# A change to a kernel

A Trainium2 kernel in Tile. Each change is traced through the code before it is run; then its result is given, and at the end why.

## The inputs

From the reference program:

~~~python
D_MODEL = 1024
BATCH = 1
SEQ = 256
DEPTH = 1
GLA_HEADS = 4
GLA_DK = D_MODEL // 2
GLA_DV = D_MODEL
GLA_DKH = GLA_DK // GLA_HEADS
GLA_DVH = GLA_DV // GLA_HEADS
GATE_RANK = 16
GATE_TAU = 16.0
CHUNK = 64
CONV_DIM = D_MODEL
CONV_WIDTH = 3
IN_SIZES = (GLA_DK, GLA_DK, GLA_DV, GATE_RANK, GLA_DV, CONV_DIM, CONV_DIM, CONV_DIM, D_MODEL, D_MODEL)
IN_COLS = sum(IN_SIZES)
IN_SPLITS = tuple(int(s) for s in np.cumsum(IN_SIZES)[:-1])
N_GROUPS = 8
EXPERTS_PER_GROUP = 8
N_EXPERTS = N_GROUPS * EXPERTS_PER_GROUP
TOP_K = 2
D_EXPERT = D_MODEL // 2
MOE_BLOCK = 256
EPS = 1e-6
kernel_name = "hybrid_gla_shortconv_hiermoe_adaln"
_drawn_inputs = setup_inputs
def setup_inputs(seed: int = 0) -> dict:
    key = jax.random.key(seed)
    ks = jax.random.split(key, 24)
    D, L = D_MODEL, DEPTH
    def nrm(k, shape, scale):
        return jax.random.normal(k, shape, jnp.float32) * scale
    return {
        "x": nrm(ks[0], (BATCH, SEQ, D), 1.0),
        "c": nrm(ks[1], (BATCH, D), 1.0),
        "mod_w": nrm(ks[2], (L, D, 6 * D), 0.5 * D ** -0.5),
        "mod_b": nrm(ks[3], (L, 6 * D), 0.02),
        "norm1_g": 1.0 + nrm(ks[4], (L, D), 0.02),
        "w_in": nrm(ks[5], (L, D, IN_COLS), D ** -0.5),
        "gate_w2": nrm(ks[6], (L, GATE_RANK, GLA_DK), GATE_RANK ** -0.5),
        "gate_b": nrm(ks[7], (L, GLA_DK), 0.1),
        "gla_norm_g": 1.0 + nrm(ks[8], (L, GLA_DV), 0.02),
        "conv_w": nrm(ks[9], (L, CONV_WIDTH, CONV_DIM), CONV_WIDTH ** -0.5),
        "w_gla_out": nrm(ks[10], (L, GLA_DV, D), GLA_DV ** -0.5),
        "w_conv_out": nrm(ks[11], (L, CONV_DIM, D), CONV_DIM ** -0.5),
        "w_out": nrm(ks[12], (L, D, D), D ** -0.5),
        "norm2_g": 1.0 + nrm(ks[13], (L, D), 0.02),
        "router_group_w": nrm(ks[14], (L, D, N_GROUPS), D ** -0.5),
        "router_group_b": nrm(ks[15], (L, N_GROUPS), 0.01),
        "router_expert_w": nrm(ks[16], (L, D, N_EXPERTS), D ** -0.5),
        "router_expert_b": nrm(ks[17], (L, N_EXPERTS), 0.01),
        "expert_w1": nrm(ks[18], (L, N_EXPERTS, D, D_EXPERT), D ** -0.5),
        "expert_w3": nrm(ks[19], (L, N_EXPERTS, D, D_EXPERT), D ** -0.5),
        "expert_w2": nrm(ks[20], (L, N_EXPERTS, D_EXPERT, D), D_EXPERT ** -0.5),
        "final_norm_g": 1.0 + nrm(ks[21], (D,), 0.02),
    }
def setup_inputs(seed=0):
    import zlib
    import numpy as np
    out = dict(_drawn_inputs(seed))
    spreads = {}
    factors = {'norm1_g': 5.977,
     'gate_w2': 3.72,
     'gate_b': 8.0,
     'gla_norm_g': 64.0,
     'norm2_g': 24.999,
     'router_group_b': 64.0,
     'router_expert_b': 64.0,
     'final_norm_g': 7.704}
    for name, (base, spread) in spreads.items():
        noise = np.random.default_rng([zlib.crc32(name.encode()), seed]).standard_normal(out[name].shape)
        drawn = base * np.exp(spread * noise) if base else spread * noise
        out[name] = __import__('jax').numpy.asarray(drawn.astype(out[name].dtype))
    for name, factor in factors.items():
        out[name] = (out[name] * factor).astype(out[name].dtype)
    return out
~~~

## The kernel

This version passes the check below. Parts that the changes do not touch are left out, as marked.

~~~python
from contextlib import ExitStack
import concourse.bass as bass
import concourse.tile as tile
from concourse import mybir
from concourse._compat import with_exitstack
F32 = mybir.dt.float32
F32R = mybir.dt.float32r
BF = mybir.dt.bfloat16
I32 = mybir.dt.int32
U32 = mybir.dt.uint32
AF = mybir.ActivationFunctionType
OP = mybir.AluOpType
AX = mybir.AxisListType
D = 1024
KT = 8
TOK = 256
TT = 2
H = 4
NE = 64
CAP = 32
EPG = 4
NGRP = NE // EPG
NU = 12
NOV = 15
# ... lines 25 to 30 stand in the diff
LA = 5
SPLIT = ("T6", "T7", "T3")
EPS = 1e-6
CB, CN1, CN2, CGG, CCW, CGB, NCOL = 0, 48, 56, 64, 72, 96, 100
class Stream:
    def __init__(self, nc, pool, ring, blocks, units):
        self.nc, self.pool, self.ring, self.blocks, self.units = nc, pool, ring, blocks, units
        self.nb, self.at, self.last = 0, {}, {}
        self.tiles, self.tags, self.n = {}, {}, 0
    def bfree(self, i):
        if self.nb < len(self.blocks):
            key, src = self.blocks[self.nb]
            self.nb += 1
# ... lines 44 to 61 left out
    def free(self, tag):
        if self.n == len(self.units):
            return
        key, pieces = self.units[self.n]
        self.n += 1
        t = self.slot(tag)
        self.tiles[key], self.tags[key] = t, tag
        for dst, src in pieces:
            self.nc.sync.dma_start(dst(t), src)
    def done(self, key, keep=False):
        tag = self.tags.pop(key)
        del self.tiles[key]
        if not keep:
            self.free(tag)
        return tag
@with_exitstack
def trunk_kernel(ctx: ExitStack, tc: tile.TileContext, xT: bass.AP, c: bass.AP, modw: bass.AP,
                 cols: bass.AP, win: bass.AP, wgd: bass.AP, gw2: bass.AP, wr: bass.AP,
                 rb: bass.AP, fg: bass.AP, ew: bass.AP, out: bass.AP):
    nc = tc.nc
    V, S, T, G = nc.vector, nc.scalar, nc.tensor, nc.gpsimd
    sm = ctx.enter_context(tc.tile_pool(name="sm", bufs=1))
    big = ctx.enter_context(tc.tile_pool(name="big", bufs=1))
    pm = ctx.enter_context(tc.tile_pool(name="pm", bufs=1, space=bass.MemoryType.PSUM))
    pz_cm = tc.tile_pool(name="pz", bufs=1, space=bass.MemoryType.PSUM)
    pz = pz_cm.__enter__()
    ctx.enter_context(tc.manual_schedule())
    rot = {"m": 0, "z": 0}
    mring = [0, 1, 2, 3]
    def mt(*shape):
        i = mring[rot["m"] % len(mring)]
        rot["m"] += 1
        return pm.tile([128, *(shape or (512,))], F32, name="m", tag=f"M{i}")
    def zt(*shape):
        i = rot["z"] % 4
        rot["z"] += 1
        return pz.tile([128, *(shape or (2, TOK))], F32, name="z", tag=f"Z{i}")
    def bcast_rows(ap, n):
# ... lines 100 to 112 stand in the diff
    for n, b in enumerate(MODS):
        mod_at.setdefault(b, []).append((4 + n // 4, n % 4))
    blocks = []
# ... lines 116 to 123 stand in the diff
        for m, i in mod_at.get(j - LA, ()):
            blocks.append((("m", m, i), modw[m, :, 1024 * i:1024 * i + 1024]))
    units = []
    last = NGRP - 1
    for g in range(NGRP):
        for u in range(NU):
            if g < last or u < KT:
                units.append((("e", g, u), [(lambda t: t, ew[g, u])]))
                continue
            c0, cw, fs = LASTW[u - KT]
            pieces = []
            for n, f in enumerate(fs):
                src = ew[g, KT + f].rearrange("p (j d) -> p j d", j=EPG)[:, :, c0:c0 + cw]
# ... lines 137 to 139 left out
    ring = big.tile([128, NB, 1024], F32, name="ring", tag="R")
    st = Stream(nc, big, ring, blocks, units)
    def unit(*u):
        return st.tiles[u].rearrange("p (b k) -> p b k", b=4)
    xt = big.tile([128, 4, 1024], F32, name="xt", tag="T5")
    cB, scr = xt[:, 2], xt[:, 3]
# ... lines 146 to 154 stand in the diff
    wgt = e11[:, 1024:1280].rearrange("p (k r) -> p k r", k=KT)
    gw2t = e11[:, 1536:2048]
    gdt = e11[:, 2048:2304]
    jp = e11[:, 2304:2432].bitcast(I32)
    gt2 = sm.tile([128, 1024], F32, name="gt")
    wrt = gt2[:, 0:576].rearrange("p (k e) -> p k e", k=KT)
    rbt = gt2[:, 576:648]
# ... lines 162 to 169 stand in the diff
    ident = sm.tile([128, 128], F32, name="ident")
    V.tensor_scalar(ident, jp, 0.0, None, op0=OP.is_equal)
    cmask = sm.tile([128, 128], I32, name="cmask")
    V.tensor_scalar(cmask, jp, 0.0, None, op0=OP.is_ge)
# ... lines 174 to 181 stand in the diff
    G.iota(iog, pattern=[[128, NGRP + 4]], base=0, channel_multiplier=0,
           allow_small_or_imprecise_dtypes=True)
    G.memset(smask, 1.0)
    G.memset(smask.rearrange("p (c t) -> p c t", t=64)[:, :, 0:1], 0.0)
    P1 = sm.tile([128, 2, TT, 128], F32, name="P1")
    G.memset(P1, 0.0)
    for h in range(H):
        G.memset(P1[32 * h:32 * h + 1, h // 2, h % 2], 1.0)
    scr2 = sm.tile([128, 256], F32, name="scr2")
    modc = sm.tile([128, 48], F32, name="modc")
    dum = sm.tile([128, 1], F32, name="dum")
    def mod_blk(i, b):
        V.scalar_tensor_tensor(scr, st.block("m", i, b), 1.0, cB, op0=OP.mult, op1=OP.mult,
                               accum_out=modc[:, 4 * i + b:4 * i + b + 1])
        st.bdone("m", i, b)
    def mod_add(i):
        s = slice(4 * i, 4 * i + 4)
        V.tensor_add(modc[:, s], modc[:, s], colt[:, CB + 4 * i:CB + 4 * i + 4])
    t8 = big.tile([128, 2, 2048], F32, name="t8", tag="T8")
    xnt, hf = (t8[:, i].rearrange("p (k t) -> p k t", k=KT) for i in range(2))
    A1 = sm.tile([128, KT], F32, name="A1")
    hhl = big.tile([128, 2, KT, TOK], F32R, name="hhl", tag="T4")
    hl = (hhl[:, 0], hhl[:, 1])
# ... lines 205 to 211 stand in the diff
            mod_blk(2 * i, b)
            mod_blk(2 * i + 1, b)
        S.activation(A1[:, k:k + 1], modc[:, 8 * i + b:8 * i + b + 1], AF.Identity,
                     scale=colt[:, CN1 + k:CN1 + k + 1], bias=b1[:, k:k + 1])
        sh = modc[:, 8 * i + 4 + b:8 * i + 5 + b]
        S.activation(sh, sh, AF.Identity, bias=colt[:, CB + 8 * i + 4 + b:CB + 8 * i + 5 + b])
        S.activation(hf[:, k], xnt[:, k], AF.Identity, scale=A1[:, k:k + 1], bias=sh)
        S.copy(hl[0][:, k], hf[:, k])
    def h_lo(k):
        V.tensor_sub(hl[1][:, k], hf[:, k], hl[0][:, k].bitcast(F32))
    for i in range(2):
        ps = mt()
        T.matmul(ps, onesf[0:1, :], crow[:, 512 * i:512 * i + 512], start=True, stop=True)
        S.activation(cB[:, 512 * i:512 * i + 512], ps, AF.Silu)
# ... lines 226 to 251 stand in the diff
        return p % 3 if p <= XS else (p - XS - 1) % 2
    def sp(b):
        return spt[sp_slot(b)][:, b % 2]
    def split_h(b):
        if b >= len(items):
            return
        kind, n, i = items[b]
        S.copy(sp(b)[:, 0], st.block("w", n, i))
    def split_l(b):
        if b >= len(items):
            return
        kind, n, i = items[b]
        t = sp(b)
        V.tensor_sub(t[:, 1], st.block("w", n, i), t[:, 0].bitcast(F32))
        st.bdone("w", n, i)
    PASSES = ((0, 0), (0, 1), (1, 0))
    def mm_blk(b, ps, rhs, k0=0, k1=KT, clear=True):
        t = sp(b).rearrange("p s (k m) -> p s k m", k=KT)
        for k in range(k0, k1):
# ... lines 271 to 284 stand in the diff
            for n, (ws, rs) in enumerate(PASSES):
                for hh in range(2):
                    T.matmul(pv[tt][hh], hl[rs][:, kk, 128 * tt:128 * tt + 128],
                             t[:, ws, 512 * hh:512 * hh + 512],
# ... lines 289 to 304 stand in the diff
    def late_loads():
        S.dma_start(wrt, wr)
        S.dma_start(rbt, bcast_rows(rb, 72))
    L = {}
    t9 = big.tile([128, 4, 1024], F32, name="t9", tag="T9")
    gb = big.tile([128, 4, H, TOK], F32, name="gb", tag="T10")
    la, bb, eb, enb = (t9[:, i].rearrange("p (h t) -> p h t", h=H) for i in range(4))
    L["sr"], L["osq"] = (t9[:, 2 * i:2 * i + 2].rearrange("p a (k t) -> p (a k) t", t=TOK) for i in range(2))
    L["v"] = t8[:, 0].rearrange("p (t d) -> p t d", t=2)
    L["o"] = hf
    ekb, qt, kt_, ks = (gb[:, i] for i in range(4))
    decay = sm.tile([128, H, 4], F32, name="decay")
    b4 = bb.rearrange("p h (c t) -> p (h c) t", t=64)
    def gate0():
        ps = zt(512)
        for k in range(KT):
            j = k % 4
            T.matmul(ps[32 * j:32 * j + 32, :TOK], wgt[:, k], hf[:, k], start=(k < 4), stop=(k >= 4))
        L["pg"] = ps
    def gate0b():
        S.copy(gdt, L["pg"][:, :TOK])
    def gate1(i):
        ps = zt()
        for j in range(2):
            h = 2 * i + j
            T.matmul(ps[:, j], gw2t[:, 128 * h:128 * h + 128], gdt, start=True, stop=True)
        L["pg", i] = ps
    def gate_abs():
        for h in range(H):
            S.activation(bb[:, h], L["pg", h // 2][:, h % 2], AF.Abs, bias=colt[:, CGB + h:CGB + h + 1])
    def gate_min():
        for h in range(H):
            S.activation(la[:, h], L["pg", h // 2][:, h % 2], AF.Relu, bias=ngb[:, h:h + 1], scale=-1.0)
    def gate2():
        S.activation(bb, bb, AF.Exp, scale=-1.0)
    def gate3():
        S.activation(bb, bb, AF.Ln, bias=onec)
    def gate4():
        V.tensor_add(la, la, bb)
        V.tensor_tensor_scan(fl(bb), smask, fl(la), 0.0, op0=OP.mult, op1=OP.add)
    def gate5():
        S.activation(eb, bb, AF.Exp, scale=-1.0 / 16)
    def gate6():
        V.tensor_sub(ekb.rearrange("p h (c t) -> p (h c) t", t=64),
                     b4[:, :, 63:64].to_broadcast([128, 16, 64]), b4)
    def gate7():
        V.tensor_copy(decay, eb.rearrange("p h (c t) -> p h c t", t=64)[:, :, :, 63])
    def gate8():
        S.activation(enb, bb, AF.Exp, scale=1.0 / 16)
        S.activation(ekb, ekb, AF.Exp, scale=-1.0 / 16)
    def gla_setup():
        g2 = big.tile([128, 4, 1024], F32, name="gc", tag="T11")
        L["kst"] = g2[:, 0].rearrange("p (t d) -> p t d", t=2)
        L["at"] = g2[:, 1].rearrange("p (t h i) -> p t h i", t=2, h=H)
        for ch, i in ((1, 2), (2, 3), (3, 0)):
            L["S", ch] = g2[:, i].rearrange("p (h d) -> p h d", h=H)
        G.memset(g2[:, 1], 0.0)
    def gla_kst():
        L["pk"] = []
        for tt in range(TT):
            ps = mt(H, 128)
            for h in range(H):
                T.transpose(ps[:, h], ks[:, h, 128 * tt:128 * tt + 128], ident)
            L["pk"].append(ps)
    def gla_kst2():
        for tt in range(TT):
            S.copy(L["kst"][:, tt], fl(L["pk"][tt]))
    def gla_attn():
        L["pa"] = []
        for tt in range(TT):
            s = slice(128 * tt, 128 * tt + 128)
            ps = mt(H, 128)
            for h in range(H):
                T.matmul(ps[:, h], kt_[:, h, s], qt[:, h, s], start=True, stop=True)
            L["pa"].append(ps)
    def gla_attn2(tt):
        V.copy_predicated(L["at"][:, tt], cmask[:, None, :].to_broadcast([128, H, 128]), L["pa"][tt])
    def gla_state(*chs):
        for ch in chs:
            L["ps", ch] = [mt(2, 256) for _ in range(2)]
        for h in range(H):
            for ch in chs:
                tt, r = ch // 2, slice(64 * (ch % 2), 64 * (ch % 2) + 64)
                T.matmul(L["ps", ch][h // 2][:, h % 2], L["kst"][r, tt, 128 * h:128 * h + 128],
                         L["v"][r, tt, 256 * h:256 * h + 256], start=True, stop=True)
    def gla_state2(ch):
        new = L["S", ch + 1]
        for h in range(H):
            if ch == 0:
                S.copy(new[:, h], L["ps", ch][h // 2][:, h % 2])
            else:
                V.scalar_tensor_tensor(new[:, h], L["S", ch][:, h], decay[:, h, ch:ch + 1],
                                       L["ps", ch][h // 2][:, h % 2], op0=OP.mult, op1=OP.add)
    def gla_o(h):
        ps = mt(2, TOK)
        vt = L["v"]
        for a in range(2):
            f = 256 * h + 128 * a
            for tt in range(TT):
                s = slice(128 * tt, 128 * tt + 128)
                T.matmul(ps[:, a, s], vt[:, tt, f:f + 128], L["at"][:, tt, h],
                         start=(a == 0 and tt == 0), stop=False, skip_group_check=True)
            for ch in range(1, 4):
                s = slice(64 * ch, 64 * ch + 64)
                T.matmul(ps[:, a, s], L["S", ch][:, h, 128 * a:128 * a + 128], qt[:, h, s],
                         start=False, stop=(a == 1 and ch == 3), skip_group_check=True)
        L["po", h] = ps
    def gla_o2(h):
        S.copy(L["o"][:, 2 * h:2 * h + 2], L["po", h])
        S.activation(L["osq"][:, 2 * h:2 * h + 2], L["po", h], AF.Square)
    def gla_ss():
        ps = mt()
        for a in range(2):
            for h in range(H):
                T.matmul(ps[32 * h:32 * h + 32, :TOK], onesf[:, :32], L["osq"][:, 2 * h + a],
                         start=(a == 0), stop=(a == 1))
        L["pr"] = ps
    def gla_ss2():
        S.activation(scr2, L["pr"][:, :TOK], AF.Sqrt, bias=epsc, scale=1.0 / 256)
    def gla_ss3():
        V.reciprocal(scr2, scr2)
    def gla_ss4():
        L["rso"] = []
        for h in range(H):
            if h % 2 == 0:
                L["rso"].append(mt(2, TOK))
            T.matmul(L["rso"][h // 2][:, h % 2], P1[:, h // 2, h % 2], scr2, start=True, stop=True)
    def o_norm(h):
        oT = L["o"]
        o = oT[:, 2 * h:2 * h + 2]
        V.tensor_mul(o, o, L["rso"][h // 2][:, h % 2:h % 2 + 1].to_broadcast([128, 2, TOK]))
        for k in (2 * h, 2 * h + 1):
            V.scalar_tensor_tensor(oT[:, k], oT[:, k], colt[:, CGG + k:CGG + k + 1], L["sr"][:, k],
                                   op0=OP.mult, op1=OP.mult)
    def put_h(dst, x, s):
        S.copy(dst[:, 0, s], x)
    def put_l(dst, x, s):
        V.tensor_sub(dst[:, 1, s], x, dst[:, 0, s].bitcast(F32))
    def o_split(h, f):
        if f is put_h and h == 0:
            L["ohl"] = big.tile([128, 2, KT, TOK], F32R, name="ohl", tag="T10")
        f(L["ohl"], L["o"][:, 2 * h:2 * h + 2], slice(2 * h, 2 * h + 2))
    def conv_tap0(s):
        for k in range(s.start, s.stop):
            S.activation(L["cu"][:, 1, k], L["cu"][:, 0, k], AF.Identity, scale=colt[:, CCW + 16 + k:CCW + 17 + k])
    def conv_taps(s):
        for k in range(s.start, s.stop):
            u, t = L["cu"][:, 0, k], L["cu"][:, 1, k]
            for j in (1, 0):
                d = 2 - j
                V.scalar_tensor_tensor(t[:, d:], u[:, :TOK - d], colt[:, CCW + 8 * j + k:CCW + 8 * j + k + 1],
                                       t[:, d:], op0=OP.mult, op1=OP.add)
    todo = {}
    def at(i, f, *a):
        todo.setdefault(i, []).append((f, a))
    def first(i, f, *a):
# ... lines 461 to 512 stand in the diff
            if i == 3:
                at(b, mod_add, m)
    A2 = sm.tile([128, KT], F32, name="A2")
    B2 = modc[:, 24:32]
    rconst = sm.tile([128, 72], F32, name="rconst")
    ssq = sm.tile([128, TT, 5], F32, name="ssq")
    r8 = xt[:, 2:4].rearrange("p a b -> p (a b)")
    def pre_router():
        V.scalar_tensor_tensor(A2, modc[:, 32:40], 1.0, colt[:, CN2:CN2 + 8], op0=OP.add, op1=OP.mult)
        ps = mt()
        for k in range(KT):
            T.matmul(ps[:, :72], B2[:, k:k + 1].to_broadcast([128, 128]), wrt[:, k],
                     start=(k == 0), stop=(k == KT - 1))
        V.tensor_add(rconst, ps[:, :72], rbt)
        V.tensor_mul(wrt, wrt, A2[:, :, None].to_broadcast([128, KT, 72]))
        S.activation(dum, epsc, AF.Sqrt)
    at(74, pre_router)
    def x1_out(k, ps):
        V.scalar_tensor_tensor(xres[:, k], ps, modc[:, 16 + k:17 + k], xres[:, k], op0=OP.mult, op1=OP.add)
    def x1_logits(k, pt):
        for tt in range(TT):
            s = slice(128 * tt, 128 * tt + 128)
            T.transpose(pt(tt), xres[:, k, s], ident)
            T.matmul(L["pl"][:, tt, :72], xres[:, k, s], wrt[:, k], start=(k == 0 and tt == 0),
                     stop=(k == 7), skip_group_check=True)
    def x1_stats(q):
        pt = mt(TT, 2, 128)
        for j in range(2):
            x1_logits(2 * q + j, lambda tt: pt[:, tt, j])
        for tt in range(TT):
            S.activation(scr2, fl(pt[:, tt]), AF.Square, accum_out=ssq[:, tt, q:q + 1])
        acc4 = L["acc"].rearrange("p t (q d) -> p t q d", q=4)
        S.copy(acc4[:, :, q], pt.rearrange("p t j d -> p t (j d)"))
    def x1_stat(k):
        pt = [mt(128) for _ in range(TT)]
        x1_logits(k, lambda tt: pt[tt])
        c = slice(128 * k, 128 * k + 128)
        V.tensor_copy(L["acc"][:, 1, c], pt[1])
        S.activation(scr2[:, 0:128], pt[0], AF.Square, accum_out=ssq[:, 0, k - 3:k - 2])
        V.scalar_tensor_tensor(scr2[:, 128:256], L["acc"][:, 1, c], 1.0, L["acc"][:, 1, c], op0=OP.mult, op1=OP.mult,
                               accum_out=ssq[:, 1, k - 3:k - 2])
        S.copy(L["acc"][:, 0, c], pt[0])
    pv = [[zt(512) for _ in range(2)] for _ in range(TT)]
    pk, pq = ([pm.tile([128, 2, TOK], F32, name="m", tag=f"M{2 * j + i}") for i in range(2)] for j in range(2))
    ps = None
    def conv_setup():
        L["cu"] = big.tile([128, 2, KT, TOK], F32, name="cu", tag="T11")
    def c_evac(s, ps):
        S.copy(L["cu"][:, 0, s], ps)
    def q_evac():
        for j in range(2):
            V.scalar_tensor_tensor(qt[:, 2 * j:2 * j + 2], pq[j], 128.0 ** -0.5, eb[:, 2 * j:2 * j + 2],
                                   op0=OP.mult, op1=OP.mult)
    def k_evac(j):
        s = slice(2 * j, 2 * j + 2)
        V.tensor_mul(ks[:, s], pk[j], ekb[:, s])
        V.tensor_mul(kt_[:, s], pk[j], enb[:, s])
    def b_evac(q, ps):
        if q == 0:
            L["chl"] = big.tile([128, 2, KT, TOK], F32R, name="chl", tag="T9")
        x = L["cu"][:, 1, 2 * q:2 * q + 2]
        V.tensor_mul(x, x, ps)
    def b_high(q):
        s = slice(2 * q, 2 * q + 2)
        put_h(L["chl"], L["cu"][:, 1, s], s)
    def b_low(q):
        s = slice(2 * q, 2 * q + 2)
        put_l(L["chl"], L["cu"][:, 1, s], s)
        if q == 3:
            st.free("T11")
    def v_evac():
        for hh in range(2):
            for tt in range(TT):
                (V.tensor_copy if tt else S.copy)(L["v"][:, tt, 512 * hh:512 * hh + 512], pv[tt][hh])
# ... lines 587 to 593 stand in the diff
            at(b + 1, x1_stat, 4 + i)
            return
        half = int(n[1:])
        q = 2 * half + i // 2
        s = slice(2 * q, 2 * q + 2)
        if i % 2 == 0:
            return
        if kind == "r":
            pre(b + 5, r_evac, q, ps)
        elif kind == "c":
            if q == 0:
                pre(b + 5, conv_setup)
            pre(b + 5, c_evac, s, ps)
        elif kind == "h":
            V.tensor_mul(L["cu"][:, 0, s], L["cu"][:, 0, s], ps)
            at(b + 1, conv_tap0, s)
            at(b + 2, conv_taps, s)
        elif kind == "b":
            pre(b + 4, b_evac, q, ps)
            at(b + 5, b_high, q)
            at(b + 6, b_low, q)
        elif kind in "ag":
            if kind == "a" and q == 0:
                L["sg"] = big.tile([128, 2, KT, TOK], F32, name="sg", tag="T8")
            S.activation(L["sg"][:, 0 if kind == "a" else 1, s], ps, AF.Sigmoid)
        elif kind == "A":
            V.tensor_mul(L["sg"][:, 0, s], L["sg"][:, 0, s], ps)
            if q == 3:
                st.free("T10")
        elif kind == "C":
            if q == 0:
                L["yhl"] = big.tile([128, 2, KT, TOK], F32R, name="yhl", tag="T4")
            y, t = L["sg"][:, 0, s], L["sg"][:, 1, s]
            V.tensor_mul(t, t, ps)
            V.tensor_add(y, y, t)
            put_h(L["yhl"], y, s)
            if q < 3:
                at(b + 1, put_l, L["yhl"], y, s)
            else:
                put_l(L["yhl"], y, s)
                at(b, st.free, "T9")
                at(b + 2, o_setup)
        elif kind == "O":
# ... lines 637 to 639 left out
    def o_setup():
        wk = big.tile([128, 2, TT, D], F32, name="wk", tag="T8")
        L["acc"], L["h2"] = wk[:, 0], wk[:, 1]
        L["pl"] = mt(2, 128)
        mring.remove((rot["m"] - 1) % 4)
        rot["m"] = 0
    def run(b):
        for f, a in todo.pop(b, []):
            f(*a)
    pend = None
    nb = len(items)
    for b in range(LA):
# ... lines 652 to 669 stand in the diff
            evac(b, *pend)
        run((b, "pre"))
# ... lines 672 to 681 stand in the diff
            if n == "O0" and i == 0:
                mm_blk(b, ps[:, 0], rhs, 0, 6)
                mm_blk(b + 1, ps[:, 1], rhs, 0, 6, clear=False)
                mm_blk(b, ps[:, 0], rhs, 6, 8)
            elif n == "O0" and i == 1:
                mm_blk(b, ps[:, 1], rhs, 6, 8)
            elif n == "O1" and i >= 2:
# ... lines 689 to 691 left out
        pend = (kind, n, i, ps)
        if b % 2 and all(sp_slot(a) != sp_slot(b) for a in range(b + 1, nb)):
            st.free(SPLIT[sp_slot(b)])
    st.free("T4")
    evac(nb, *pend)
    run(nb)
    run(nb + 1)
    acc, h2 = L["acc"], L["h2"]
    assert not todo
    rs = sm.tile([128, 4], F32, name="rs")
    pl = L["pl"]
    V.tensor_reduce(rs[:, 2:4], ssq, axis=AX.X, op=OP.add)
    S.activation(rs[:, 0:2], rs[:, 2:4], AF.Sqrt, bias=epsc, scale=1.0 / D)
    V.reciprocal(rs[:, 0:2], rs[:, 0:2])
# ... lines 706 to 729 left out
    osum = sm.tile([128, 2, 64], BF, name="osum")
    def keep_warm(n):
        for _ in range(n):
            T.matmul(warm, ident, xres[:, 0:2].rearrange("p k t -> p (k t)"), start=True, stop=True)
    warm = zt(512)
    rank = sm.tile([128, 2, 2], F32, name="rank")
    dst = sm.tile([128, 2, 2], F32, name="dst")
    dov = sm.tile([128, 2, 2], F32, name="dov")
    wt = sm.tile([128, 2, 2], F32, name="wt")
    dg = sm.tile([128, 4, NGRP], F32, name="dg")
    dgo = sm.tile([128, 4, 4], F32, name="dgo")
    ebi = sm.tile([128, 3, 16], I32, name="ebi")
    for tt in range(TT):
        V.scalar_tensor_tensor(lg[:, tt], pl[:, tt, :72], rs[:, tt:tt + 1], rconst, op0=OP.mult, op1=OP.add)
    for tt in range(TT):
        V.max(gm[:, tt], lg[:, tt, :8])
    for tt in range(TT):
        V.max_index(gi[:, tt], gm[:, tt], lg[:, tt, :8])
    for tt in range(TT):
        S.activation(h2[:, tt], acc[:, tt], AF.Copy, scale=rs[:, tt:tt + 1])
    V.tensor_tensor(off8, io[:, None, :8].to_broadcast([128, 2, 8]), gi[:, :, 0:1].to_broadcast([128, 2, 8]),
                    op=OP.not_equal)
    V.scalar_tensor_tensor(lm.rearrange("p t (g e) -> p t g e", g=8), off8[:, :, :, None].to_broadcast([128, 2, 8, 8]),
                           -3.0e38, lg[:, :, 8:72].rearrange("p t (g e) -> p t g e", g=8), op0=OP.mult, op1=OP.add)
    for tt in range(TT):
        V.max(em[:, tt], lm[:, tt])
    for tt in range(TT):
        V.max_index(ei[:, tt], em[:, tt], lm[:, tt])
    V.tensor_tensor(OO, io[:, None, None, :64].to_broadcast([128, 2, 2, 64]),
                    ei[:, :, 0:2, None].to_broadcast([128, 2, 2, 64]), op=OP.is_equal)
# ... lines 760 to 762 left out
    pc = mt(4, 64)
    T.matmul(pc[:, 0], tri, osum[:, 0], start=True, stop=True)
    T.matmul(pc[:, 1], tri, osum[:, 1], start=True, stop=False)
    T.matmul(pc[:, 1], onesb, osum[:, 0], start=False, stop=True)
    T.matmul(pc[:, 2], onesb, osum[:, 0], start=True, stop=False)
    T.matmul(pc[:, 2], onesb, osum[:, 1], start=False, stop=True)
    keep_warm(WARM[1])
    for tt in range(TT):
# ... lines 771 to 774 left out
    V.tensor_scalar(big8, rank, float(CAP), 8192.0, op0=OP.is_ge, op1=OP.mult)
    V.tensor_add(dst, dst, big8)
    S.copy(cnt, pc[:, 2])
    pz_cm.__exit__(None, None, None)
    pa = ctx.enter_context(tc.tile_pool(name="pa", bufs=2, space=bass.MemoryType.PSUM))
    mring[:] = [(mring[0] + i) % 4 for i in range(4)]
    rot["m"] = 0
    def weights():
        V.tensor_scalar(nm[:, :, 0], gm[:, :, 0], -1.0, None, op0=OP.mult)
        V.tensor_scalar(nm[:, :, 1], em[:, :, 0], -1.0, None, op0=OP.mult)
        for tt in range(TT):
            S.activation(ex[:, 0:8], lg[:, tt, :8], AF.Exp, bias=nm[:, tt, 0:1], accum_out=zz[:, tt, 0:1])
            S.activation(ex, lm[:, tt], AF.Exp, bias=nm[:, tt, 1:2], accum_out=zz[:, tt, 1:2])
            S.activation(pw[:, tt], em[:, tt, 0:2], AF.Exp, bias=nm[:, tt, 1:2])
        V.reciprocal(zz, zz)
        for tt in range(TT):
            V.tensor_scalar(pw[:, tt], pw[:, tt], zz[:, tt, 1:2], None, op0=OP.mult)
        V.tensor_add(rs[:, 2:4], pw[:, :, 0], pw[:, :, 1])
        V.reciprocal(rs[:, 2:4], rs[:, 2:4])
        for tt in range(TT):
            V.tensor_scalar(wt[:, tt], pw[:, tt], rs[:, 2 + tt:3 + tt], zz[:, tt, 0:1], op0=OP.mult, op1=OP.mult)
    def overflow_tables():
        V.tensor_scalar(xb, cnt, float(CAP), None, op0=OP.is_gt)
        for m in range(2, 8):
            V.scalar_tensor_tensor(xb, cnt, float(CAP * m), xb, op0=OP.is_gt, op1=OP.add)
        V.tensor_tensor_scan(incl, onesf[:, :64], xb, 0.0, op0=OP.mult, op1=OP.add)
# ... lines 801 to 805 left out
        V.scalar_tensor_tensor(dov, ovs, float(CAP), rank, op0=OP.mult, op1=OP.add)
        V.tensor_scalar(big8, rank, float(CAP), 8192.0, op0=OP.is_lt, op1=OP.mult)
# ... lines 808 to 815 left out
        V.tensor_reduce(ef, cmp, axis=AX.X, op=OP.add)
# ... lines 817 to 829 left out
        ps = mt(2, 128)
# ... lines 831 to 845 left out
        for tt in range(TT):
# ... lines 847 to 849 left out
        ps = mt(TT, 128)
        for tt in range(TT):
# ... lines 852 to 871 left out
    def evac_y(ps, c0=0, c1=D):
        V.tensor_mul(X["y"][:, c0:c1], ps[:, c0:c1], X["g2r"][:, c0:c1])
    def combine(key, c0=0, c1=D):
# ... lines 875 to 882 left out
    for tt in range(TT):
        V.tensor_scalar(P1[:, 0, tt], io, dst[:, tt, 0:1], None, op0=OP.is_equal)
    for tt in range(TT):
# ... lines 886 to 892 left out
        for tt in range(TT):
# ... lines 894 to 905 left out
    def overflow(tag):
        n = nc.values_load(ebi[0:1, 0, 15:16], min_val=0, max_val=NOV)
        rows = ew.rearrange("g u p (j d) -> (g u p) j d", j=EPG)
        with tc.If(n > 0):
            for og in range(4):
                with tc.If(n > 4 * og):
                    nb = min(4, NOV - 4 * og)
                    regs = []
                    for j in range(nb):
                        b = 4 * og + j
                        regs.append((G.value_load(ebi[0:1, 1, b:b + 1], min_val=0, max_val=NGRP - 1),
                                     G.value_load(ebi[0:1, 2, b:b + 1], min_val=0, max_val=EPG - 1)))
                    def load(u):
                        t = st.slot(tag).rearrange("p (j d) -> p j d", j=EPG)
                        for j in range(EPG):
                            hi, lo = regs[min(j, nb - 1)]
                            G.dma_start(t[:, j:j + 1], rows[bass.ds(hi * (NU * 128) + u * 128, 128),
                                                                 bass.ds(lo, 1)])
# ... lines 924 to 927 left out
                    ps = pa.tile([128, D], F32, name="a")
                    for u in range(KT):
                        l1_unit(ps, "o", u, load(u))
                    act(ps)
                    ps = pa.tile([128, D], F32, name="a")
                    for f in range(4):
                        l2_unit(ps, f, load(KT + f))
# ... lines 935 to 939 left out
    for g in range(NGRP):
        if g == OVG:
            combine(g - 1)
            held = st.done(("e", g - 1, NU - 1), keep=True)
# ... lines 944 to 947 left out
            st.free(held)
        ps = pa.tile([128, D], F32, name="a")
        for u in range(KT):
# ... lines 951 to 953 left out
            st.done(("e", g, u))
# ... lines 955 to 964 left out
        if g == last:
            S.dma_start(fgr, bcast_rows(fg, D))
        act(ps)
        ps = pa.tile([128, D], F32, name="a")
        if g < last:
            for f in range(4):
                l2_unit(ps, f, unit("e", g, KT + f))
                if not (g + 1 == OVG and f == 3):
                    st.done(("e", g, KT + f))
            evac_y(ps)
    S.activation(dum, epsc, AF.Sqrt)
    def last_mm(u):
        c0, cw, fs = LASTW[u]
        w = st.tiles["e", last, KT + u].rearrange("p (n j d) -> p n j d", n=len(fs), j=EPG)
        for n, f in enumerate(fs):
            for j in range(EPG):
                T.matmul(ps[32 * j:32 * j + 32, c0:c0 + cw], gT[:, f, 32 * j:32 * j + 32], w[:, n, j],
                         start=(f == 0), stop=(f == 3))
    def last_part(n, c0, c1, tail=False):
        evac_y(ps, c0, c1)
        combine(last, c0, c1)
        for tt in range(TT):
            a = acc[:, tt, c0:c1]
            if tail and tt == 1:
                V.scalar_tensor_tensor(sq[:, c0:c1], a, 1.0, a, op0=OP.mult, op1=OP.mult,
                                       accum_out=ssq[:, tt, n:n + 1])
            else:
                S.activation(sq[:, c0:c1], a, AF.Square, accum_out=ssq[:, tt, n:n + 1])
    def last_weigh(c0, c1):
        V.tensor_mul(acc[:, :, c0:c1], acc[:, :, c0:c1], fgr[:, None, c0:c1].to_broadcast([128, TT, c1 - c0]))
# ... lines 995 to 1002 left out
    last_part(2, 768, D, True)
    V.tensor_reduce(rs[:, 2:4], ssq[:, :, 0:3], axis=AX.X, op=OP.add)
    S.activation(rs[:, 0:2], rs[:, 2:4], AF.Sqrt, bias=epsc, scale=1.0 / D)
    last_weigh(768, D)
    V.reciprocal(rs[:, 0:2], rs[:, 0:2])
    for hh in range(2):
        s = slice(512 * hh, 512 * hh + 512)
        V.tensor_scalar(acc[:, 0, s], acc[:, 0, s], rs[:, 0:1], None, op0=OP.mult)
        nc.sync.dma_start(out[0:128, s], acc[:, 0, s])
        S.activation(acc[:, 1, s], acc[:, 1, s], AF.Copy, scale=rs[:, 1:2])
        S.dma_start(out[128:256, s], acc[:, 1, s])
_INS = ["xT", "c", "modw", "cols", "win", "wgd", "gw2", "wr", "rb", "fg", "ew"]
def layouts(inp):
    import numpy as np
    a = {k: np.asarray(v) for k, v in inp.items()}
    def col(v):
        return v.reshape(-1, 128).T
    def fm(w):
        return w.reshape(KT, 128, 4, 128).transpose(1, 2, 0, 3).reshape(128, 4096)
    units = [(1, 0), (0, 0), (1, 1), (0, 1)] + [(ch, i) for ch in (2, 3, 4, 5) for i in range(2)]
    mw = a["mod_w"][0].reshape(D, 6, 2, 4, 128).transpose(1, 2, 4, 3, 0)
    mods = [mw[u].reshape(128, 4096) for u in units]
    modw = np.stack(mods)
    mb = a["mod_b"][0].reshape(6, 2, 512)
    mb = np.concatenate([mb[u] for u in units])
    cols = np.concatenate([col(mb), col(a["norm1_g"][0]), col(a["norm2_g"][0]), col(a["gla_norm_g"][0]),
                           col(a["conv_w"][0]), col(a["gate_b"][0])], axis=1)
# ... lines 1030 to 1036 stand in the diff
    for n in ("w_gla_out", "w_conv_out", "w_out"):
        win += [fm(a[n][0][:, 512 * i:512 * i + 512]) for i in range(2)]
    w13 = np.concatenate([a["expert_w1"][0], a["expert_w3"][0]], axis=2).reshape(NGRP, EPG, KT, 128, 1024)
    w2 = a["expert_w2"][0].reshape(NGRP, EPG, 4, 128, 1024)
    ew = np.concatenate([w13, w2], axis=2).transpose(0, 2, 3, 1, 4).reshape(NGRP, NU, 128, 4096)
    rw = np.concatenate([a["router_group_w"][0], a["router_expert_w"][0]], axis=1)
    return {
        "xT": a["x"][0].T.reshape(KT, 128, TOK).transpose(1, 0, 2).reshape(128, KT, TOK),
        "c": a["c"][0],
        "modw": modw, "cols": cols, "win": np.stack(win),
        "wgd": np.pad(w[:, 2048:2064].reshape(KT, 128, 16).transpose(1, 0, 2), ((0, 0), (0, 0), (0, 16))),
        "gw2": np.tile(np.pad(a["gate_w2"][0], ((0, 16), (0, 0))), (4, 1)),
        "wr": rw.reshape(KT, 128, 72).transpose(1, 0, 2),
# ... lines 1050 to 1052 left out
def kernel(**inputs):
# ... lines 1054 to 1058 left out
    for name, a in layouts(inputs).items():
        a = np.ascontiguousarray(a)
        arrays[f"in_{name}_dram"] = a
        args[name] = nc.dram_tensor(f"in_{name}_dram", a.shape, mybir.dt.from_np(a.dtype), kind="ExternalInput").ap()
    res = nc.dram_tensor("out_0_dram", (TOK, D), F32, kind="ExternalOutput").ap()
# ... lines 1064 to 1066 left out
    return r.results[0]["out_0_dram"].reshape(1, TOK, D)
~~~

## The check

Each version is built for the chip and then run in the instruction-level simulator with its race detector on. The run must end, and the outputs must be finite and agree with the reference within bounds. A version can fail by a data race, a semaphore race, a deadlock, NaN or inf, wrong values, a read of memory that it has not written, or a refusal by the build. The simulator fills memory that was never written with NaN and refuses most reads of bytes that still belong to an earlier tile. Tile gives a tile its slot at its first write; tiles of one tag take their slots in the order in which the code first writes them, while other ready work may be reordered; a deadlock over slots is found when the kernel is built. The race detector takes semaphore waits and drains, with what follows from them, as order. Queue order serves between TensorE's matmuls and transposes, except in the row-tile case below; on another engine it does not order a compute instruction's write after an earlier compute instruction's read, whatever the distance. It also counts as data races, when nothing orders them, two engines on one PSUM bank and 32-partition quadrant, reads included; two matmuls from different row tiles of one tiling mode into one bank and quadrant; and two Pool instructions in which different Q7 cores both read or both write the same 16 partitions, the cores being counted from each operand's start partition. A wait on an engine's compute instruction covers its earlier compute instructions. Most reads of SBUF or PSUM bytes last written under another tensor's name are refused, padding included.

## Change 1, to the kernel above

~~~diff
--- before.py
+++ after.py
@@ -25,6 +25,7 @@
 LASTW = ((0, 512, (0, 1)), (0, 512, (2, 3)), (512, 256, (0, 1, 2, 3)), (768, 256, (0, 1, 2, 3)))
 NB = 12
 WARM = (4, 2)
+START = (8, 4, 4)
 XS = 38
 MODS = (19, 24, 26, 26, 27, 28, 28, 29, 29, 30, 30, 31, 31, 31, 32, 32, 33, 47, 47, 49, 52, 52, 53, 53, 55, 56, 57,
         57, 59, 60, 62, 65)
@@ -100,13 +101,12 @@
         return bass.AP(tensor=ap.tensor, offset=ap.offset, ap=[[0, 128], [1, n]])
     def fl(t):
         return t.rearrange("p a b -> p (a b)")
-    worder = ["v0", "v1", "q", "k", "r0", "r1", "c0", "c1", "h0", "h1", "b0", "b1",
+    worder = ["v0", "v1", "qk0", "qk1", "r0", "r1", "c0", "c1", "h0", "h1", "b0", "b1",
               "a0", "a1", "g0", "g1", "A0", "A1", "C0", "C1", "O0", "O1"]
     wpos = {n: i for i, n in enumerate(worder)}
     items = []
-    for half, vn in (("A", "v0"), ("B", "v1")):
-        items += [("v" + half, vn, i) for i in range(4)]
-        items += [(n + half, n, i + 2 * (half == "B")) for n in "qk" for i in range(2)]
+    for k in range(KT):
+        items += [("v", f"v{k // 4}", k % 4), ("qk", f"qk{k // 4}", k % 4)]
     for n in worder[4:]:
         items += [(n[0], n, i) for i in range(4)]
     mod_at = {}
@@ -116,8 +116,8 @@
     for j in range(len(items) + LA):
         if j < len(items):
             kind, n, i = items[j]
-            if kind[0] == "v":
-                o = 2 * (kind == "vB")
+            if kind == "v":
+                o = 2 * int(n[1:])
                 blocks += [(("m", o, i), modw[o, :, 1024 * i:1024 * i + 1024]),
                            (("m", o + 1, i), modw[o + 1, :, 1024 * i:1024 * i + 1024])]
             blocks.append((("w", n, i), win[wpos[n], :, 1024 * i:1024 * i + 1024]))
@@ -146,9 +146,9 @@
     xres = xt[:, 0:2].rearrange("p a (k t) -> p (a k) t", t=TOK)
     e11 = big.tile([128, 4096], F32, name="e11", tag="T11")
     crow = e11[0:1, 3072:4096]
-    nc.sync.dma_start(crow, bass.AP(tensor=c.tensor, offset=c.offset, ap=[[D, 1], [1, D]]))
+    S.dma_start(crow, bass.AP(tensor=c.tensor, offset=c.offset, ap=[[D, 1], [1, D]]))
     for i in range(2):
-        nc.sync.dma_start(xres[:, 4 * i:4 * i + 4], xT[:, 4 * i:4 * i + 4])
+        (S if i else nc.sync).dma_start(xres[:, 4 * i:4 * i + 4], xT[:, 4 * i:4 * i + 4])
     colt = sm.tile([128, NCOL], F32, name="colt")
     S.dma_start(colt, cols)
     smask = e11[:, 0:1024]
@@ -162,8 +162,15 @@
     for i in range(NB):
         st.bfree(i)
     G.iota(jp, pattern=[[1, 128]], base=0, channel_multiplier=-1)
+    onesb = sm.tile([128, 128], BF, name="onesb")
+    V.memset(onesb, 1.0)
     onesf = sm.tile([128, 128], F32, name="onesf")
     V.memset(onesf, 1.0)
+    cold = zt(512)
+    def start_warm(n):
+        for _ in range(n):
+            T.matmul(cold, onesb, onesb[:, None, :].to_broadcast([128, 4, 128]), start=True, stop=True)
+    start_warm(START[0])
     epsc = sm.tile([128, 1], F32, name="epsc")
     V.memset(epsc, EPS)
     onec = onesf[:, 0:1]
@@ -174,8 +181,6 @@
     V.memset(cmask[0:64, 64:128], 0)
     tri = sm.tile([128, 128], BF, name="tri")
     V.tensor_scalar(tri, jp, 0.0, None, op0=OP.is_gt)
-    onesb = sm.tile([128, 128], BF, name="onesb")
-    V.memset(onesb, 1.0)
     io = sm.tile([128, 128], F32, name="io")
     G.iota(io, pattern=[[1, 128]], base=0, channel_multiplier=0, allow_small_or_imprecise_dtypes=True)
     iog = sm.tile([128, NGRP + 4], F32, name="iog")
@@ -205,7 +210,7 @@
     b1 = sm.tile([128, KT], F32, name="b1")
     ngb = sm.tile([128, H], F32, name="ngb")
     def xnorm(k):
-        V.tensor_mul(xnt[:, k], xres[:, k], rstd1 if k else pr1[:, :TOK])
+        (G if k else V).tensor_mul(xnt[:, k], xres[:, k], rstd1)
     def h_mod(k):
         i, b = k // 4, k % 4
         if k > 0:
@@ -226,26 +231,22 @@
     V.tensor_mul(xnt[:, 0:4], xres[:, 0:4], xres[:, 0:4])
     S.activation(xnt[:, 4:8], xres[:, 4:8], AF.Square)
     S.activation(dum, epsc, AF.Sqrt)
-    for n in (4, 2, 1):
-        V.tensor_add(xnt[:, 0:n], xnt[:, 0:n], xnt[:, n:2 * n])
-    ps = mt(2, 256)
-    for tt in range(TT):
-        T.matmul(ps[:, tt, 0:1], xnt[:, 0, 128 * tt:128 * tt + 128], onec, start=True, stop=True)
-    rc = sm.tile([128, TT], F32, name="rc")
-    S.activation(rc, ps[:, :, 0], AF.Sqrt, bias=epsc, scale=1.0 / D)
+    start_warm(START[1])
+    ps = mt()
+    for k in range(KT):
+        T.matmul(ps[:, :TOK], onesf, xnt[:, k], start=(k == 0), stop=(k == KT - 1))
+    start_warm(START[2])
+    rstd1 = scr2
+    S.activation(rstd1, ps[:, :TOK], AF.Sqrt, bias=epsc, scale=1.0 / D)
     for i in range(2):
         V.tensor_scalar(b1[:, 4 * i:4 * i + 4], colt[:, CB + 8 * i:CB + 8 * i + 4], 1.0, None, op0=OP.add)
     V.tensor_mul(b1, b1, colt[:, CN1:CN1 + 8])
     V.tensor_scalar(ngb, colt[:, CGB:CGB + H], -1.0, None, op0=OP.mult)
     mod_blk(0, 0)
-    V.reciprocal(rc, rc)
-    pr1 = mt()
-    for tt in range(TT):
-        T.transpose(pr1[:, 128 * tt:128 * tt + 128], rc[:, tt:tt + 1].to_broadcast([128, 128]), ident)
-    rstd1 = scr2
-    S.copy(rstd1, pr1[:, :TOK])
     mod_blk(1, 0)
-    xnorm(0)
+    V.reciprocal(rstd1, rstd1)
+    for k in range(KT):
+        xnorm(k)
     spt = [big.tile([128, 2, 2, 1024], F32R, name="sp", tag=t) for t in SPLIT]
     def sp_slot(b):
         p = b // 2
@@ -271,14 +272,14 @@
             for n, (ws, rs) in enumerate(PASSES):
                 T.matmul(ps, t[:, ws, k], rhs[rs][:, k], start=(clear and k == 0 and n == 0),
                          stop=(k == KT - 1 and n == 2), skip_group_check=True)
-    def mm_half(b, kind, i, pb):
-        t = sp(b).rearrange("p s (j k m) -> p s j k m", j=2, k=4)
-        for j in range(2):
-            for k in range(4):
-                for n, (ws, rs) in enumerate(PASSES):
-                    T.matmul(pb[i % 2][:, j], t[:, ws, j, k], hl[rs][:, k + 4 * (i // 2)],
-                             start=(kind[1] == "A" and j == 0 and k == 0 and n == 0),
-                             stop=(kind[1] == "B" and j == 1 and k == 3 and n == 2), skip_group_check=True)
+    def mm_qk(b, kk):
+        t = sp(b).rearrange("p s (h m) -> p s h m", h=2 * H)
+        for h in range(2 * H):
+            pb = (pq, pk)[h // H][h % H // 2]
+            for n, (ws, rs) in enumerate(PASSES):
+                T.matmul(pb[:, h % 2], t[:, ws, h], hl[rs][:, kk],
+                         start=(kk == 0 and h % 2 == 0 and n == 0),
+                         stop=(kk == KT - 1 and h % 2 == 1 and n == 2), skip_group_check=True)
     def mm_v(b, kk, pv):
         t = sp(b)
         for tt in range(TT):
@@ -289,16 +290,13 @@
                              start=(kk == 0 and n == 0), stop=(kk == 7 and n == 2))
     def prep(b):
         kind, n, i = items[b]
-        k = 4 * (kind == "vB") + i
-        if kind[0] == "v":
-            h_mod(k)
+        if kind == "v":
+            h_mod(b // 2)
         if b > 0:
             split_l(b - 1)
         split_h(b)
-        if kind[0] == "v":
-            if k < KT - 1:
-                xnorm(k + 1)
-            h_lo(k)
+        if kind == "v":
+            h_lo(b // 2)
     def small_loads():
         S.dma_start(wgt, wgd)
         S.dma_start(gw2t, gw2)
@@ -461,52 +459,52 @@
         todo.setdefault((i, "first"), []).append((f, a))
     def pre(i, f, *a):
         todo.setdefault((i, "pre"), []).append((f, a))
-    at(1, small_loads)
-    at(12, late_loads)
-    first(12, lambda: v_evac())
-    at(13, gate0)
-    first(14, gate0b)
-    at(14, gate1, 0)
-    at(14, gate1, 1)
-    first(15, gate_abs)
-    pre(15, gate_min)
-    first(16, gate2)
-    first(17, gate3)
-    at(17, gate4)
-    at(18, gate6)
-    first(19, gate5)
-    first(20, gate8)
-    at(20, gate7)
-    at(20, lambda: k_evac(0))
-    at(21, lambda: k_evac(1))
-    at(22, lambda: q_evac())
-    at(22, gla_setup)
-    at(24, gla_kst)
-    at(25, gla_attn)
-    first(25, gla_kst2)
-    pre(26, gla_attn2, 0)
-    pre(26, gla_attn2, 1)
-    at(26, gla_state, 0, 1)
-    first(27, gla_state2, 0)
-    pre(27, gla_state2, 1)
-    at(28, gla_state, 2)
-    pre(29, gla_state2, 2)
-    at(30, gla_o, 0)
-    at(30, gla_o, 1)
-    first(31, gla_o2, 0)
-    first(31, gla_o2, 1)
-    at(31, gla_o, 2)
-    at(31, gla_o, 3)
-    first(32, gla_o2, 2)
-    first(32, gla_o2, 3)
-    at(33, gla_ss)
-    first(34, gla_ss2)
-    pre(35, gla_ss3)
-    at(36, gla_ss4)
+    at(8, small_loads)
+    at(14, late_loads)
+    first(15, lambda: v_evac())
+    at(16, gate0)
+    first(17, gate0b)
+    at(17, gate1, 0)
+    at(17, gate1, 1)
+    first(18, gate_abs)
+    pre(18, gate_min)
+    first(19, gate2)
+    first(20, gate3)
+    at(20, gate4)
+    at(21, gate6)
+    first(22, gate5)
+    first(23, gate8)
+    at(23, gate7)
+    at(23, lambda: k_evac(0))
+    at(24, lambda: k_evac(1))
+    at(25, lambda: q_evac())
+    at(25, gla_setup)
+    at(27, gla_kst)
+    at(28, gla_attn)
+    first(28, gla_kst2)
+    pre(29, gla_attn2, 0)
+    pre(29, gla_attn2, 1)
+    at(29, gla_state, 0, 1)
+    first(30, gla_state2, 0)
+    pre(30, gla_state2, 1)
+    at(31, gla_state, 2)
+    pre(32, gla_state2, 2)
+    at(33, gla_o, 0)
+    at(33, gla_o, 1)
+    first(34, gla_o2, 0)
+    first(34, gla_o2, 1)
+    at(34, gla_o, 2)
+    at(34, gla_o, 3)
+    first(35, gla_o2, 2)
+    first(35, gla_o2, 3)
+    at(36, gla_ss)
+    first(37, gla_ss2)
+    pre(38, gla_ss3)
+    at(39, gla_ss4)
     for h in range(H):
-        at(38 + 2 * h, o_norm, h)
-        at(40 + 2 * h, o_split, h, put_h)
-        at(41 + 2 * h, o_split, h, put_l)
+        at(41 + 2 * h, o_norm, h)
+        at(43 + 2 * h, o_split, h, put_h)
+        at(44 + 2 * h, o_split, h, put_l)
     for b, ms in mod_at.items():
         for m, i in ms:
             at(b, mod_blk, m, i)
@@ -587,7 +585,7 @@
     def r_evac(q, ps):
         S.activation(L["sr"][:, 2 * q:2 * q + 2], ps, AF.Silu)
     def evac(b, kind, n, i, ps):
-        if kind[0] in "vqk":
+        if kind in ("v", "qk"):
             return
         if n == "O1" and i >= 2:
             x1_out(4 + i, ps[i - 2][:, 0])
@@ -652,18 +650,18 @@
         prep(b)
     ahead = {}
     for b in range(LA, nb):
-        if items[b][0][0] not in "vqk":
+        if items[b][0] not in ("v", "qk"):
             ahead.setdefault(b - (LA if b // 2 <= XS + 2 else LA - 2), []).append(b)
     for b, (kind, n, i) in enumerate(items):
-        if i % 2 == 0 and kind[0] not in "vqk":
+        if i % 2 == 0 and kind not in ("v", "qk"):
             ps = (zt(), zt()) if n == "O1" and i == 2 else zt()
         nxts = ahead.get(b, ())
-        early = b + LA < nb and items[b + LA][0][0] in "vqk"
+        early = b + LA < nb and items[b + LA][0] in ("v", "qk")
         run((b, "first"))
         if early:
             prep(b + LA)
         for nxt in nxts:
-            if items[nxt - 1][0] == "kB":
+            if items[nxt - 1][0] == "qk":
                 split_l(nxt - 1)
             split_h(nxt)
         if pend:
@@ -672,10 +670,10 @@
         for nxt in nxts:
             split_l(nxt)
         run(b)
-        if kind[0] == "v":
-            mm_v(b, 4 * (kind == "vB") + i, pv)
-        elif kind[0] in "qk":
-            mm_half(b, kind, i, pq if kind[0] == "q" else pk)
+        if kind == "v":
+            mm_v(b, b // 2, pv)
+        elif kind == "qk":
+            mm_qk(b, b // 2)
         else:
             rhs = {"A": "ohl", "C": "chl", "O": "yhl"}.get(kind)
             rhs = hl if rhs is None else (L[rhs][:, 0], L[rhs][:, 1])
@@ -1030,7 +1028,7 @@
     w = a["w_in"][0]
     win = [w[512 * i:512 * i + 512, 1024:2048].reshape(4, 128, D).transpose(1, 0, 2).reshape(128, 4096)
            for i in range(2)]
-    win += [w[:, 512 * i:512 * i + 512].reshape(2, 4, 128, 4, 128).transpose(2, 0, 3, 1, 4).reshape(128, 4096)
+    win += [w[512 * i:512 * i + 512, 0:1024].reshape(4, 128, D).transpose(1, 0, 2).reshape(128, 4096)
             for i in range(2)]
     for base in (2064, 4112, 5136, 3088, 6160, 7184):
         win += [fm(w[:, base + 512 * i:base + 512 * i + 512]) for i in range(2)]
~~~

### Trace

**Step 1. Hunks in order.**
- Constant `START = (8, 4, 4)`.
- `worder`, `items` and `blocks`: sixteen items alternate `v`/`qk`; `r0` starts at b = 16.
- `crow` and half of `xres` are loaded from `S`.
- `onesb` moves up; `cold = zt(512)` takes a PSUM tile of tag Z0; warm matmuls are added.
- `xnorm` runs on `G` for k > 0, reading `rstd1` (`scr2`).
- The norm sum becomes eight matmuls into one `mt()`; `rc`, `pr1` and two transposes go.
- `mm_qk` replaces `mm_half`; banks `pq`, `pk` (M0..M3).
- `prep` uses b // 2.
- The `at`/`first`/`pre` table: the gate and GLA entries move from b to b + 3 (`o_norm` and `o_split` too).
- `evac`, `early`, `ahead` test the new kinds.
- `win` rows 2 and 3 are re-laid.

**Step 2. Items, blocks and weights.** Trip k = 0 gives ("v","v0",0), ("qk","qk0",0); k = 4 gives v1 and qk1 with i = 0; k = 7 ends with i = 3 at b = 15. For v0, `o` = 0, for v1, `o` = 2; `h_mod(b // 2)` takes `2 * i`, `2 * i + 1` with i = k // 4, so the keys match. `win` rows 2, 3 hold `w[512*i:…, 0:1024]`; block i carries 128 contraction rows by 1024 columns, q heads then k heads, and `mm_qk` cuts eight 128-column slices with `hl[rs][:, kk]`. The indices agree. Item 15's `split_l` comes from the `items[nxt - 1][0] == "qk"` branch at nxt = 16.

**Step 3. `mm_qk` accumulation.** Each bank holds two heads. At kk = 0 only h % 2 == 0, n == 0 carries `start`; the odd head finds clear bits and overwrites, as the Trainium skill's PSUM page states for groups at disjoint columns of one bank. The stop is at kk = 7. This closes.

**Step 4. Warm matmuls and the norm.** `V.memset(onesb, 1.0)` precedes `start_warm`. The moving operand is 4 × 128 = 512 columns, one bank. `cold` is never read; its last use is `start_warm(START[2])`, before `pv`. The all-ones matmul sums partitions into every row, so `rstd1` is a [128, 256] tile: square root by `S`, reciprocal by `V`, then the products. `G` reads SBUF only and writes `xnt`, which is SBUF. Legal.

**Step 5. Z rotation.** `cold` is Z0, `pv` is Z1, Z2, Z3, Z0, leaving `rot["z"]` at 5. The old code had gate0 at 13 and gate1 at 14, before the first `zt()` of r0 at 16. Now:
- b = 16: `ps = zt()` gives Z1, then `at(16, gate0)` gives Z2.
- b = 17: two `gate1` calls give Z3, Z0.
- b = 18: `ps = zt()` gives Z1 again.
- b = 20, 22, 24: Z2, Z3, Z0; b = 26 to 32: Z1, Z2, Z3, Z0.

Question: is the b = 16 tile read before b = 18 writes? Item 17 is evacuated by `evac(18, ...)`, which does `pre(b + 5, r_evac, q, ps)`, so `r_evac` is issued at 23. Tensor's matmul at b = 18 therefore waits for a ScalarE instruction traced at 23.

**Step 6. Can ScalarE reach 23?** `split_h(nxt)` at loop b serves b + 5. At b = 19 it is `split_h(24)`: pair 12, slot 0. The earlier user of slot 0 is pair 9, items 18 and 19, and item 24 overwrites the half of item 18. So `S.copy(sp(24)[:, 0], ...)` must wait for item 18's matmuls. These wait for `r_evac`, which stands behind `split_h(24)` on the in-order ScalarE queue. `r_evac` moreover writes `L["sr"]`, over `la` in T9, so it needs `gate4`, hence `gate3` (first of 20), also behind `split_h(24)` on ScalarE. In the code's order, under `tc.manual_schedule()`, this is a cycle: Tensor item 18 → `r_evac` → ScalarE order → `split_h(24)` → Tensor item 18.

Old rotation for comparison: 16 got Z3, 18 Z0, 20 Z1, 22 Z2, 24 Z3, and the read at 23 came first. The new interleaving of the gate tiles costs that distance.

**Step 7. Is that the only one? Tag T11.** `gla_setup` puts `gc` in T11 (first write at 25). `conv_setup` and the first `c_evac` are keyed to c0: items 24 and 25, `evac(26)`, `pre(31)`. These were not shifted. `cu` in T11 needs `gc` released, and its last readers are the `gla_o` matmuls, which read `L["at"]` and `L["S", ch]`.
- Old: `gla_o` 2 and 3 at 31, on Tensor before item 31's matmuls; a short cross-engine wait for `c_evac`, with no loop.
- New: `gla_o` 0, 1 at 33 and 2, 3 at 34.

`c_evac` at 31 reads the b = 24 tile, Z0, and waits for the Tensor work at 34. Tensor's item 32 takes Z0 (step 5) and needs that `c_evac` to have read it. Item 32 precedes the `gla_o` of 33 and 34 on TensorE, whose matmuls complete in program order. Hence `c_evac` → `gla_o` at 34 → Tensor order → item 32 → `c_evac`: a second cycle. It does not depend on where ScalarE places its instructions; and with four Z tags, any rotation gives b = 24 and b = 32 one tag.

**Step 8. Could reordering dissolve these?** For the first, ScalarE would have to lift `gate3` and `r_evac` over `split_h`; for the second, TensorE would have to lift `gla_o` over whole items. The manual schedule line speaks against both. Nothing printed moves them.

**Step 9. Remaining places.** `v_evac` at first of 15 follows item 14, the last `v`. It overwrites `xnt`, whose last read is in `prep(14)` at loop 9. `gate0` at 16 reads `hf`, unharmed until `gla_o2`. `gla_kst` at 27 follows `k_evac` and `q_evac` (23 to 25), which free M0..M3. `mt` starts one later than before, and `mring.remove((rot["m"] - 1) % 4)` follows the count. No race appears here.

**Step 10. Weighing.** Two slot cycles, over Z1 at b = 18 and over T11 with Z0 at b = 32, both follow from moving the GLA table by three while the r and c items stayed at 16 and 24. Values and operands look sound. The forecast is that the build reports a deadlock over slots, first at the Z1 tile of item 18.

Verdict before the run: it deadlocks (chance of passing: 6 in 100).

### Result

The version deadlocked.

~~~text
DeadlockException: Deadlock detected!
Tile gc_917 (needed by I-918, InstMemset from kernel.py::359) is waiting for a slot of tag 'T11' of pool 'big' (bufs=1); all of that tag's slots are held by e11_71.
Tile z_692 (needed by I-704, InstMatmult from kernel.py::273) is waiting for a slot of tag 'Z1' of pool 'pz' (bufs=1); all of that tag's slots are held by z_621.
If the tiles on a line above must be live at the same time, raise bufs= for their tag or give some of them another tag.
  line 1062, in kernel: with tile.TileContext(nc) as tc:
~~~

## Trying a fix

Steps 5 and 6 found the Z1 loop: z_692 is item 18's bank, z_621 item 16's. gc_917 waits for e11_71, whose reader gate4 likely sits behind it. Step 7's T11 loop would follow. Gate tiles must precede item 16, and GLA must return to its former trips.

~~~diff
--- before.py
+++ after.py
@@ -463,47 +463,47 @@
     at(14, late_loads)
     first(15, lambda: v_evac())
-    at(16, gate0)
-    first(17, gate0b)
-    at(17, gate1, 0)
-    at(17, gate1, 1)
-    first(18, gate_abs)
-    pre(18, gate_min)
-    first(19, gate2)
-    first(20, gate3)
-    at(20, gate4)
-    at(21, gate6)
-    first(22, gate5)
-    first(23, gate8)
-    at(23, gate7)
-    at(23, lambda: k_evac(0))
-    at(24, lambda: k_evac(1))
-    at(25, lambda: q_evac())
-    at(25, gla_setup)
-    at(27, gla_kst)
-    at(28, gla_attn)
-    first(28, gla_kst2)
-    pre(29, gla_attn2, 0)
-    pre(29, gla_attn2, 1)
-    at(29, gla_state, 0, 1)
-    first(30, gla_state2, 0)
-    pre(30, gla_state2, 1)
-    at(31, gla_state, 2)
-    pre(32, gla_state2, 2)
-    at(33, gla_o, 0)
-    at(33, gla_o, 1)
-    first(34, gla_o2, 0)
-    first(34, gla_o2, 1)
-    at(34, gla_o, 2)
-    at(34, gla_o, 3)
-    first(35, gla_o2, 2)
-    first(35, gla_o2, 3)
-    at(36, gla_ss)
-    first(37, gla_ss2)
-    pre(38, gla_ss3)
-    at(39, gla_ss4)
+    at(15, gate0)
+    at(15, gate0b)
+    at(15, gate1, 0)
+    at(15, gate1, 1)
+    first(16, gate_abs)
+    pre(16, gate_min)
+    first(16, gate2)
+    first(17, gate3)
+    at(17, gate4)
+    at(18, gate6)
+    first(19, gate5)
+    first(20, gate8)
+    at(20, gate7)
+    at(20, lambda: k_evac(0))
+    at(21, lambda: k_evac(1))
+    at(22, lambda: q_evac())
+    at(22, gla_setup)
+    at(24, gla_kst)
+    at(25, gla_attn)
+    first(25, gla_kst2)
+    pre(26, gla_attn2, 0)
+    pre(26, gla_attn2, 1)
+    at(26, gla_state, 0, 1)
+    first(27, gla_state2, 0)
+    pre(27, gla_state2, 1)
+    at(28, gla_state, 2)
+    pre(29, gla_state2, 2)
+    at(30, gla_o, 0)
+    at(30, gla_o, 1)
+    first(31, gla_o2, 0)
+    first(31, gla_o2, 1)
+    at(31, gla_o, 2)
+    at(31, gla_o, 3)
+    first(32, gla_o2, 2)
+    first(32, gla_o2, 3)
+    at(33, gla_ss)
+    first(34, gla_ss2)
+    pre(35, gla_ss3)
+    at(36, gla_ss4)
     for h in range(H):
-        at(41 + 2 * h, o_norm, h)
-        at(43 + 2 * h, o_split, h, put_h)
-        at(44 + 2 * h, o_split, h, put_l)
+        at(38 + 2 * h, o_norm, h)
+        at(40 + 2 * h, o_split, h, put_h)
+        at(41 + 2 * h, o_split, h, put_l)
     for b, ms in mod_at.items():
         for m, i in ms:
~~~

After v_evac, trip 15 gives Z1 to gate0 and Z2, Z3 to gate1. Items 16, 18, 20, 22 then take Z0, Z1, Z2, Z3, and item 24 returns to Z0 after r_evac at 23. gla_o ends at 31, ahead of item 32. The M rotation starts one bank later, but each bank's earlier reads precede its reuse. The remaining risk is a fault in the new prologue, such as the Pool products, that the deadlock hid. Chance of passing: 85 in 100.

The patched version passed the check.

The pass confirms that the new order of banks and the restored trips remove the deadlock; it was not run on a chip. The gate move and the GLA move were not tested apart. The patch cures the fault, but gives up the table's shift by three and puts `gate0`, its copy and `gate1` ahead of item 15's matmuls.

Two "must"s in the cause are too strong: item 16's bank has only to come back after `r_evac`, and the last `gla_o` has only to precede item 32. The forecast's "The M rotation starts one bank later" is false: three `mt()` calls replace four, so it starts one earlier, at M3.

## Why change 1 failed

The deciding rule, from the settled slot order and the code, is that a bufs=1 slot passes on only after its last reader, while each queue keeps the written order. A reader must therefore not stand behind work that needs the new tile's result.

Before the change the gate tiles were requested before item 16, so item 16's Z3 came back only at item 24, after its read at 23. The last `gla_o` stood at 31, ahead of item 32 on TensorE, so `c_evac` had T11 in time.

On a chip. The build stops while the instructions are being ordered, so no program exists and nothing reaches a chip.

The trace in hindsight. Steps 5 and 6 decided it: the Z count, and `split_h(24)` ahead of `r_evac` on ScalarE. Step 7's second cycle, recounted, holds in the failing code, but it is not what the message's T11 line shows: there `gc` waits for `e11`, not `cu` for `gc`. The patched version lacks both cycles, and the second was never run alone.

One false statement, in step 9: "`mt` starts one later than before". The earlier code made four `mt()` calls before the item loop (two for `cB`, the norm sum, `pr1`); the new one makes three, so the rotation stands one earlier. The trace's forecast does not rest on it. The result settles step 8's doubt about reordering, for the Z1 cycle.

To carry over. When tile requests that share a rotating set of bufs=1 tags are moved among others, recount which request each tag comes back to. Then check that neither the old tile's last reader nor anything ahead of it on its queue needs the new tile's first write or work that waits for it. The reader may be written later in the code than that first write: in the passing kernel `gla_o` at 31 reads `gc` after `c_evac` at 31 is written, and no loop closes.
